# A change to a kernel

A Trainium2 kernel in Tile. Each change is traced through the code before it is run; then its result is given, and at the end why.

## The inputs

From the reference program:

~~~python
D_MODEL = 1024
BATCH = 1
SEQ = 256
DEPTH = 2
GRID_W = 64
CTX_LEN = 256
N_HEADS = 8
N_KV_HEADS = 2
HEAD_DIM = 128
Q_PER_KV = N_HEADS // N_KV_HEADS
ROPE_THETA = 10000.0
Q_BLOCK = 128
GLA_HEADS = 4
GLA_DK = D_MODEL // 2 // GLA_HEADS
GLA_DV = D_MODEL // GLA_HEADS
GLA_RANK = 16
GLA_TAU = 16.0
GLA_CHUNK = 64
CONV_CH = D_MODEL
CONV_WIDTH = 31
D_FF = -(-8 * D_MODEL // (3 * 256)) * 256
ALPHA = (2.0 * DEPTH) ** 0.25
BETA = (8.0 * DEPTH) ** -0.25
NORM_EPS = 1e-6
ATT_Q = N_HEADS * HEAD_DIM
ATT_KV = N_KV_HEADS * HEAD_DIM
GLA_K = GLA_HEADS * GLA_DK
GLA_V = GLA_HEADS * GLA_DV
N_BRANCH = 3
MEM_SPLITS = (ATT_KV, ATT_KV, GLA_K, GLA_V, 2 * GLA_RANK)
REST_SPLITS = (ATT_Q, GLA_K, GLA_V, 2 * CONV_CH, N_BRANCH * D_MODEL)
MEM_COLS = sum(MEM_SPLITS)
IN_COLS = MEM_COLS + sum(REST_SPLITS)
kernel_name = 'hybrid_gla_conformer_gqa_diffusion_trunk'
_drawn_inputs = setup_inputs
def setup_inputs(seed: int = 0) -> dict:
    key = jax.random.key(seed)
    ks = jax.random.split(key, 27)
    def nrm(i, shape, scale):
        return jax.random.normal(ks[i], shape, jnp.float32) * scale
    D = D_MODEL
    L = DEPTH
    return {
        'x': nrm(0, (BATCH, SEQ, D), 1.0),
        'c': nrm(1, (BATCH, D), 1.0),
        'ctx': nrm(2, (BATCH, CTX_LEN, D), 1.0),
        'c_ctx': nrm(3, (D,), 1.0),
        'w_ada': nrm(4, (L, D, 6 * D), 0.3 * D ** -0.5),
        'b_ada': nrm(5, (L, 6 * D), 0.02),
        'w_in': nrm(6, (L, D, IN_COLS), D ** -0.5),
        'q_norm': 1.0 + nrm(7, (L, HEAD_DIM), 0.02),
        'k_norm': 1.0 + nrm(8, (L, HEAD_DIM), 0.02),
        'w_att_o': nrm(9, (L, ATT_Q, D), ATT_Q ** -0.5),
        'gla_w_a2': nrm(10, (L, 2, GLA_RANK, GLA_K), GLA_RANK ** -0.5),
        'gla_b_a': nrm(11, (L, 2, GLA_K), 0.5),
        'gla_norm': 1.0 + nrm(12, (L, GLA_DV), 0.02),
        'w_gla_o': nrm(13, (L, GLA_V, D), GLA_V ** -0.5),
        'conv_w_dw': nrm(14, (L, CONV_WIDTH, 1, CONV_CH), CONV_WIDTH ** -0.5),
        'conv_b_dw': nrm(15, (L, CONV_CH), 0.02),
        'conv_ln_g': 1.0 + nrm(16, (L, CONV_CH), 0.02),
        'conv_ln_b': nrm(17, (L, CONV_CH), 0.02),
        'w_conv_o': nrm(18, (L, CONV_CH, D), CONV_CH ** -0.5),
        'w_out': nrm(19, (L, D, D), BETA * D ** -0.5),
        'ln1_g': 1.0 + nrm(20, (L, D), 0.02),
        'ln1_b': nrm(21, (L, D), 0.02),
        'w_ff_gate': nrm(22, (L, D, D_FF), D ** -0.5),
        'w_ff_up': nrm(23, (L, D, D_FF), D ** -0.5),
        'w_ff_down': nrm(24, (L, D_FF, D), BETA * D_FF ** -0.5),
        'ln2_g': 1.0 + nrm(25, (L, D), 0.02),
        'ln2_b': nrm(26, (L, D), 0.02),
    }
def setup_inputs(seed=0):
    import zlib
    import numpy as np
    out = dict(_drawn_inputs(seed))
    spreads = {}
    factors = {'ctx': 8.0,
     'c_ctx': 8.0,
     'b_ada': 6.691,
     'q_norm': 8.0,
     'k_norm': 8.0,
     'w_att_o': 7.242,
     'gla_w_a2': 8.0,
     'gla_b_a': 8.0,
     'gla_norm': 28.108,
     'conv_b_dw': 8.0,
     'conv_ln_g': 29.324,
     'conv_ln_b': 28.357}
    for name, (base, spread) in spreads.items():
        noise = np.random.default_rng([zlib.crc32(name.encode()), seed]).standard_normal(out[name].shape)
        drawn = base * np.exp(spread * noise) if base else spread * noise
        out[name] = jnp.asarray(drawn.astype(out[name].dtype))
    for name, factor in factors.items():
        out[name] = (out[name] * factor).astype(out[name].dtype)
    return out
~~~

## The kernel

This version passes the check below. Parts that the changes do not touch are left out, as marked.

~~~python
import math
import numpy as np
import concourse.bacc as bacc
import concourse.bass as bass
import concourse.tile as tile
from concourse import mybir
from concourse.bass_utils import run_bass_kernel_spmd
from concourse.masks import make_identity
# ... lines 9 to 14 stand in the diff
DEPTH = 2
D = 1024
KC = 8
# ... lines 18 to 20 left out
CW = 31
DFF = 2816
FC = DFF // 128
# ... lines 24 to 30 stand in the diff
FM_KG, FM_QG, FM_R, FM_GA, FM_GG, FM_GATE = 0, 4, 8, 16, 24, 32
C_TAP, C_CB, C_CG, C_CBETA, C_BA, C_GN, C_QN, C_KN, NCOL = 0, 248, 256, 264, 272, 280, 282, 283, 284
# ... lines 33 to 44 stand in the diff
        return f"{s}_{self.n}"
    def T(self, tag, shape, dt=F32, name=None):
        return self.pool.tile(shape, dt, tag=tag, bufs=self.BUFS[tag], name=self.nm(name or tag))
    def PS(self, tag, shape=(128, 512)):
# ... lines 49 to 68 stand in the diff
            nc.gpsimd.tensor_scalar(out=t[:, :n], in0=in_, scalar1=mul, scalar2=add, op0=ALU.mult, op1=ALU.add)
        nc.gpsimd.tensor_tensor(out=out, in0=t[:, :n], in1=self.mhalf.to_broadcast([128, n]), op=ALU.pow)
    def split(self, hi, lo, src, eng=None):
        nc = self.nc
        nc.scalar.activation(out=hi, in_=src, func=AF.Copy)
        (eng or nc.vector).tensor_tensor(out=lo, in0=src, in1=hi.bitcast(F32), op=ALU.subtract)
    def wload(self, src, n=1024):
        nc, tc = self.nc, self.tc
        with tc.high_priority(offset=3000):
            raw = self.T("raw", [128, 1024])
            nc.sync.dma_start(out=raw[:, :n], in_=src)
            hi = self.T("whi", [128, 1024], F32R)
# ... lines 81 to 89 stand in the diff
    def fm(self, src, ps, mov, m=128):
        hi, lo = self.wload(src, KC * m)
        for k in range(KC):
            s = slice(k * m, (k + 1) * m)
            self.mm3(ps, (hi[:, s], lo[:, s]), mov[k], k == 0, k == KC - 1)
    def tm(self, srcs, stat, tiles, ncol=512, pss=None):
        pss = [self.PS("mm") for _ in tiles]
        nk = 2 * len(srcs)
        for j, src in enumerate(srcs):
            hi, lo = self.wload(src, 2 * ncol)
            for i, t in enumerate(tiles):
                for kk in range(2):
# ... lines 102 to 108 stand in the diff
                    mm(o, xl, hi[:, s], start=False, stop=(k == nk - 1))
            self.step()
        return pss
    def consts(self):
        nc, I, cp = self.nc, self.I, self.cpool
# ... lines 114 to 116 left out
        self.ident = C("ident", [128, 128])
# ... lines 118 to 129 left out
        nc, I = self.nc, self.I
# ... lines 131 to 133 left out
    def layer_consts(self, l):
        nc, I = self.nc, self.I
        cols = self.cpool.tile([128, NCOL], F32, tag="cols", bufs=1, name=self.nm("cols"))
        nc.sync.dma_start(out=cols, in_=I["cols"][l])
        half = self.T("half", [128, NCOL])
        nc.vector.tensor_scalar(out=half, in0=cols, scalar1=0.5, scalar2=None, op0=ALU.mult)
# ... lines 140 to 157 stand in the diff
    def ada_gen(self, l, r, res):
        nc, I = self.nc, self.I
        ps = self.PS("mm")
        for k in range(KC):
            for hf in range(2):
                raw = self.T("raw", [128, 1024])
                c0 = r * 2048 + hf * 1024
                nc.sync.dma_start(out=raw, in_=I["w_ada"][l, k * 128:(k + 1) * 128, c0:c0 + 1024])
                for g in range(2):
                    gg = 2 * hf + g
# ... lines 168 to 176 stand in the diff
            nc.tensor.transpose(tr[:, t, :], m[:, t * 128:(t + 1) * 128], self.ident)
        mc = self.T("mc", [128, 32], name="modcol")
# ... lines 179 to 182 left out
        if r == 0:
            for s in range(2):
                nc.vector.tensor_scalar(out=mc[:, s * 16 + 8:s * 16 + 16], in0=mc[:, s * 16 + 8:s * 16 + 16],
                                        scalar1=1.0, scalar2=None, op0=ALU.add)
        if r == 2:
# ... lines 188 to 203 stand in the diff
        nc.vector.bn_aggr(out=mv, in_=st)
        rs = self.T("sm", [128, 1])
        self.rstd(rs, mv[:, 1:2], None, EPS, 1)
        return mv, rs
    def modulate(self, xn, s, shc, scc, h, col):
        nc = self.nc
        for k2 in range(0, KC, 2):
# ... lines 211 to 215 left out
            for kk in range(2):
# ... lines 217 to 222 left out
                nc.vector.tensor_scalar(out=t, in0=tr[:, kk, :], scalar1=scc[:, k:k + 1], scalar2=shc[:, k:k + 1],
                                        op0=ALU.mult, op1=ALU.add)
                nc.vector.tensor_tensor(out=lo[:, a], in0=t, in1=hi[:, a].bitcast(F32), op=ALU.subtract)
# ... lines 226 to 234 stand in the diff
        nc.scalar.activation(out=self.v[:, t, :], in_=ps[:, 256:512], func=AF.Copy)
        kn = self.T("h1", [128, 2, 128], name="kn")
# ... lines 237 to 272 stand in the diff
            nc.tensor.transpose(tr[:, h, :], qr[:, h, :], self.ident)
        qT = self.T("qt", [128, 4, 128], name="qT")
        nc.scalar.activation(out=qT, in_=tr, func=AF.Copy, scale=1.0 if rope else self.col[:, C_QN:C_QN + 1])
        self.qT[(t, n)] = (qT, sc)
    def attend(self, st, n, oa, ntok):
        nc = self.nc
        ko = 0 if st == 0 else 256
        nk = 512 - ko
# ... lines 281 to 287 stand in the diff
                ps = self.PS("sd")
                nc.tensor.matmul(ps[:, :nk], qT[:, hh, :], self.kT[:, n, ko:512], start=True, stop=True)
                mx = self.T("sm", [128, 1])
                nc.vector.tensor_reduce(out=mx, in_=ps[:, :nk], op=ALU.max, axis=AX.X)
# ... lines 292 to 298 stand in the diff
                ri = self.T("sm", [128, 1])
                nc.vector.reciprocal(out=ri, in_=sm)
                nc.vector.tensor_scalar(out=P[:, :nk], in0=P[:, :nk], scalar1=ri, scalar2=None, op0=ALU.mult)
# ... lines 302 to 326 stand in the diff
                nc.vector.tensor_scalar(out=sums[s][:, d, 0:256], in0=ps[:, s * 256:(s + 1) * 256], scalar1=b,
                                        scalar2=0.0, op0=ALU.add, op1=ALU.min)
# ... lines 329 to 339 left out
    def gla_head(self, h, kq, vg, og, last):
# ... lines 341 to 344 left out
        X, at = {}, {}
        order = (1, 0)
# ... lines 347 to 399 left out
        S = {}
        for s in order:
            need = [(0, 0), (1, 1)] if s == 0 else [(0, 0), (0, 1), (1, 1), (1, 0)]
# ... lines 403 to 409 stand in the diff
                before[(0, 0)], before[(1, 1)] = S[0], S[1]
            for r in range(len(need) // 2):
                up = self.PS("sd", (128, 2, 256))
                for d in range(2):
# ... lines 414 to 420 stand in the diff
                    else:
                        e = E[s][:, d, NSUM - 2 + c:NSUM - 1 + c]
# ... lines 423 to 456 left out
    def conv_gen(self, ys, grp, ntok, hl):
        nc = self.nc
        cpg = 512 // ntok
        y = ys[grp]
        for ci in range(cpg):
            k = grp * cpg + ci
            tap = lambda t: self.hcol[:, C_TAP + k * CW + t:C_TAP + k * CW + t + 1]
            cb = self.col[:, C_CB + k:C_CB + k + 1]
# ... lines 465 to 481 stand in the diff
                nc.gpsimd.tensor_tensor(out=self.csum_v(ntok), in0=self.csum_v(ntok), in1=yv, op=ALU.add)
            yield
    def csum_v(self, ntok):
        return self.csum.rearrange("p (s t) -> p s t", t=256)[:, :ntok // 256, :]
    def conv_fin(self, ys, ntok, hl):
        nc = self.nc
        cpg = 512 // ntok
        ng = KC // cpg
        pm = self.PS("sd")
# ... lines 491 to 503 stand in the diff
                nc.gpsimd.tensor_copy(av, sq)
            else:
# ... lines 506 to 509 left out
        for t in range(nt):
            nc.tensor.matmul(pv[:, t:t + 1], acc[:, t * 128:(t + 1) * 128], self.onecol, start=True, stop=True)
        var = self.T("sm", [128, 4])
# ... lines 513 to 519 stand in the diff
        pr = self.PS("sd")
        for t in range(nt):
# ... lines 522 to 563 stand in the diff
                                    op0=ALU.subtract, op1=ALU.mult)
            nc.vector.tensor_tensor(out=u[n], in0=u[n], in1=ln[0][:, a], op=ALU.mult)
            nc.vector.tensor_tensor(out=u[n], in0=u[n], in1=ln[1][:, a], op=ALU.add)
            nc.sync.dma_start(out=xdst[t][:, a], in_=u[n])
            if nxt is not None:
                nc.vector.bn_stats(out=st[:, n, :], in_=u[n])
# ... lines 570 to 602 stand in the diff
            mv, rs = self.stats(st)
            for n in range(2):
                nc.vector.tensor_scalar(out=x[n], in0=x[n], scalar1=mv[:, 0:1], scalar2=rs, op0=ALU.subtract,
                                        op1=ALU.mult)
            xn[t] = x
            if t == 1:
# ... lines 609 to 614 stand in the diff
        mgd = [tc.dram_tile([8, 128, 512], F32, name=f"mgd{i}") for i in range(2 * DEPTH)]
        xsrc = I["x"]
# ... lines 617 to 619 left out
    def layer(self, l, xn, mod, x0, x1, x2, mgd):
        nc, tc, I = self.nc, self.tc, self.I
        last = l == DEPTH - 1
        tiles = [0, 1] if last else [0, 1, 2, 3]
        ntok = 128 * len(tiles)
        cpg = 512 // ntok
        ng = KC // cpg
# ... lines 627 to 629 left out
        def step(n=1):
            if ada:
                try:
                    next(ada[0])
                except StopIteration:
                    ada.pop(0)
            self.step(n)
        def movs(units):
# ... lines 638 to 655 stand in the diff
        stat = lambda t, k: (h[k][0][:, t * 128:(t + 1) * 128], h[k][1][:, t * 128:(t + 1) * 128])
# ... lines 657 to 676 stand in the diff
        for t in range(4):
            self.k_proc(t, pss[t], t < 2)
        pg = self.PS("mm")
# ... lines 680 to 700 stand in the diff
            self.fm(I["wfm"][l, FM_KG + hd], ps, h)
            for s in range(2):
                nc.scalar.activation(out=kq[s][:, 0, :], in_=ps[:, s * 256:(s + 1) * 256], func=AF.Copy)
            step()
            ps = self.PS("mm")
            self.fm(I["wfm"][l, FM_QG + hd], ps[:, :ntok], hx)
            for s in range(ntok // 256):
# ... lines 708 to 714 stand in the diff
                    o = pss[t][:, :256]
                    for kk in range(4):
                        k = 4 * j + kk
                        s = slice(kk * 256, (kk + 1) * 256)
                        xh, xl = stat(t, k)
                        mm(o, xh, hi[:, s], start=(k == 0), stop=False)
                        mm(o, xh, lo[:, s], start=False, stop=False)
                        mm(o, xl, hi[:, s], start=False, stop=(k == KC - 1))
                step()
# ... lines 724 to 747 stand in the diff
                if i < 2:
                    nc.sync.dma_start(out=mgd[i][g], in_=p)
                else:
                    hi, lo = pair()
                    self.split(hi, lo, p)
                    out.append((hi, lo))
            return out
# ... lines 755 to 769 stand in the diff
        finish([fin])
        branch(1, hl_cv, 2, None)
# ... lines 772 to 778 stand in the diff
        finish(heads)
        while ada:
            step()
# ... lines 782 to 788 stand in the diff
            hi, lo = pair()
            self.split(hi, lo, th)
            ogs.append((hi, lo))
        mg = branch(2, ogs, 1, sg)
        def tok(units):
            def f(t, k):
# ... lines 795 to 807 stand in the diff
        mov = movs(h2)
# ... lines 809 to 837 stand in the diff
    row = (t // 64).astype(np.float32)
# ... lines 839 to 842 left out
    ce = np.repeat(c, 2, axis=1)
    se = np.stack([s, -s], axis=-1).reshape(256, 128)
    cs = np.stack([ce, se], axis=1).reshape(2, 128, 2, 128)
# ... lines 846 to 851 left out
def pack(x, c, ctx, c_ctx, w_ada, b_ada, w_in, q_norm, k_norm, w_att_o, gla_w_a2, gla_b_a, gla_norm, w_gla_o,
         conv_w_dw, conv_b_dw, conv_ln_g, conv_ln_b, w_conv_o, w_out, ln1_g, ln1_b, w_ff_gate, w_ff_up, w_ff_down,
         ln2_g, ln2_b):
    L = DEPTH
# ... lines 856 to 870 left out
    w2 = np.zeros((L, 4, 32, 2, 128), np.float32)
# ... lines 872 to 889 left out
def kernel(**inputs):
    arrays = pack(**{k: np.asarray(v) for k, v in inputs.items()})
    nc = bacc.Bacc("TRN2", target_bir_lowering=False, num_devices=1)
    I = {k: nc.dram_tensor("in_" + k, a.shape, mybir.dt.from_np(a.dtype), kind="ExternalInput").ap()
         for k, a in arrays.items()}
    O = {"out": nc.dram_tensor("out_x", (2, 128, D), F32, kind="ExternalOutput").ap()}
    with tile.TileContext(nc) as tc:
        with tc.tile_pool(name="cp", bufs=1) as cpool, tc.tile_pool(name="sb", bufs=1) as pool, \
                tc.tile_pool(name="ps", bufs=1, space=bass.MemoryType.PSUM) as psum:
# ... lines 899 to 901 left out
~~~

## The check

Each version is built for the chip and then run in the instruction-level simulator with its race detector on. The run must end, and the outputs must be finite and agree with the reference within bounds. A version can fail by a data race, a semaphore race, a deadlock, NaN or inf, wrong values, a read of memory that it has not written, or a refusal by the build. The simulator fills memory that was never written with NaN and refuses most reads of bytes that still belong to an earlier tile. Tile gives a tile its slot at its first write; tiles of one tag take their slots in the order in which the code first writes them, while other ready work may be reordered; a deadlock over slots is found when the kernel is built. The race detector takes semaphore waits and drains, with what follows from them, as order. Queue order serves between TensorE's matmuls and transposes, except in the row-tile case below; on another engine it does not order a compute instruction's write after an earlier compute instruction's read, whatever the distance. It also counts as data races, when nothing orders them, two engines on one PSUM bank and 32-partition quadrant, reads included; two matmuls from different row tiles of one tiling mode into one bank and quadrant; and two Pool instructions in which different Q7 cores both read or both write the same 16 partitions, the cores being counted from each operand's start partition. A wait on an engine's compute instruction covers its earlier compute instructions. Most reads of SBUF or PSUM bytes last written under another tensor's name are refused, padding included.

## Change 1, to the kernel above

~~~diff
--- before.py
+++ after.py
@@ -9,6 +9,7 @@
 F32 = mybir.dt.float32
 F32R = mybir.dt.float32r
 U8 = mybir.dt.uint8
+BF16 = mybir.dt.bfloat16
 AF = mybir.ActivationFunctionType
 ALU = mybir.AluOpType
 AX = mybir.AxisListType
@@ -24,7 +25,8 @@
 ALPHA = (2.0 * DEPTH) ** 0.25
 EPS = 1e-6
 QSCALE = 128 ** -0.5
-CONV_LAG = (1000, 1000)
+CONV_LAG = (2500, 2500)
+NX_GLU, NX_FF = 2, 3
 LEVELS = (1, 2, 4, 8, 16, 32, 64)
 OFF = {1: 0, 2: 256, 4: 384, 8: 448, 16: 480, 32: 496, 64: 504, 128: 508}
 NSUM = 510
@@ -33,12 +35,16 @@
 def cap(t, off, dims):
     a = t[:]
     return bass.AP(tensor=a.tensor, offset=a.offset + off, ap=[list(a.ap[0])] + [list(d) for d in dims])
+def win(y, sel, off):
+    return cap(y, sel.start * 271 + off, [[271, sel.stop - sel.start], [1, 256]])
 class Trunk:
-    BUFS = dict(hl=32, y=8, qt=8, kv=2, g=8, raw=3, whi=3, wlo=2, t2=6, h1=7, t4=4, sm=18, mod=2, mc=4, half=1, w2=1, cacc=1)
+    BUFS = dict(hl=32, y=8, qt=8, kv=2, g=6, raw=3, whi=3, wlo=2, t4=4, tA=3, tB=5, pt=2, S=4, h1=4, sm=32, st=6,
+                mc=3, half=1, cacc=1, jk=1)
     def __init__(self, nc, tc, I, O, pool, psum, cpool):
         self.nc, self.tc, self.I, self.O = nc, tc, I, O
         self.pool, self.psum, self.cpool = pool, psum, cpool
         self.n = 0
+        self.fenced = self.lastmm = None
         self.bg = []
     def nm(self, s):
         self.n += 1
@@ -49,20 +55,14 @@
         return self.psum.tile(list(shape), F32, tag=tag, bufs=dict(mm=4, tr=2, sd=2)[tag], name=self.nm(tag))
     def step(self, n=1):
         for _ in range(n):
-            if not self.bg:
-                return
-            g = self.bg.pop(0)
-            try:
-                next(g)
-                self.bg.insert(0, g)
-            except StopIteration:
-                pass
-    def drain(self, until=None):
-        while self.bg and (until is None or until in self.bg):
-            self.step()
+            for g in self.bg[:2]:
+                try:
+                    next(g)
+                except StopIteration:
+                    self.bg.remove(g)
     def rstd(self, out, in_, mul, add, n):
         nc = self.nc
-        t = self.T("sm", [128, 8])
+        t = self.T("sm", [128, 4])
         if mul is None:
             nc.gpsimd.tensor_scalar(out=t[:, :n], in0=in_, scalar1=add, scalar2=None, op0=ALU.add)
         else:
@@ -81,9 +81,18 @@
             lo = self.T("wlo", [128, 1024], F32R)
             self.split(hi[:, :n], lo[:, :n], raw[:, :n])
         return hi, lo
+    def mm(self, *a, **k):
+        i = self.nc.tensor.matmul(*a, **k)
+        if self.fenced is not None:
+            self.tc.add_manual_dep(i.ins, self.fenced, mybir.DependencyInfo(
+                mybir.DependencyClass.NoSync, mybir.DependencyReason.DATA), reason="order")
+            self.fenced = None
+        self.lastmm = i.ins.name
+    def fence(self):
+        self.fenced = self.lastmm
     def mm3(self, ps, w, xs, first, last):
         (wh, wl), (xh, xl) = w, xs
-        mm = self.nc.tensor.matmul
+        mm = self.mm
         mm(ps, wh, xh, start=first, stop=False)
         mm(ps, wh, xl, start=False, stop=False)
         mm(ps, wl, xh, start=False, stop=last)
@@ -102,7 +111,7 @@
                     k = 2 * j + kk
                     s = slice(kk * ncol, (kk + 1) * ncol)
                     xh, xl = stat(t, k)
-                    mm = self.nc.tensor.matmul
+                    mm = self.mm
                     o = pss[i][:, :ncol]
                     mm(o, xh, hi[:, s], start=(k == 0), stop=False)
                     mm(o, xh, lo[:, s], start=False, stop=False)
@@ -140,18 +149,18 @@
         self.col, self.hcol = cols, half
         qk = self.T("h1", [128, 2, 128], name="qk")
         nc.sync.dma_start(out=qk, in_=I["qknorm"][l].unsqueeze(0).to_broadcast([128, 2, 128]))
-        cs = self.T("t2", [128, 2, 2, 128], name="cs")
+        cs = self.T("tB", [128, 2, 2, 128], name="cs")
         nc.sync.dma_start(out=cs, in_=I["cossin"])
-        self.rope = self.T("t4", [128, 2, 2, 2, 128], name="rope")
+        self.rope = [self.T("tA", [128, 2, 2, 128], name="rope") for _ in range(2)]
         for w in range(2):
             for t in range(2):
-                nc.gpsimd.tensor_tensor(out=self.rope[:, w, t], in0=cs[:, t],
+                nc.gpsimd.tensor_tensor(out=self.rope[w][:, t], in0=cs[:, t],
                                         in1=qk[:, w:w + 1, :].to_broadcast([128, 2, 128]), op=ALU.mult)
     def silu_c(self):
         nc = self.nc
-        c = self.T("t2", [128, KC, 32])
+        c = self.T("tB", [128, KC, 32])
         nc.sync.dma_start(out=c, in_=self.I["cc"])
-        t = self.T("t2", [128, KC, 32])
+        t = self.T("tB", [128, KC, 32])
         nc.scalar.activation(out=t, in_=c, func=AF.Tanh, scale=0.5)
         nc.vector.tensor_scalar(out=t, in0=t, scalar1=0.5, scalar2=0.5, op0=ALU.mult, op1=ALU.add)
         nc.vector.tensor_tensor(out=self.sc, in0=t, in1=c, op=ALU.mult)
@@ -168,9 +177,9 @@
                     nc.tensor.matmul(ps[32 * gg:32 * gg + 32, :], self.sc[:, k, :], raw[:, g * 512:(g + 1) * 512],
                                      start=(k == 0), stop=(k == KC - 1))
             yield
-        b = self.T("t2", [128, 512])
+        b = self.T("tB", [128, 512])
         nc.sync.dma_start(out=b, in_=I["b_ada"][l, r])
-        m = self.T("mod", [128, 512])
+        m = self.T("tB", [128, 512])
         nc.vector.tensor_tensor(out=m, in0=ps, in1=b, op=ALU.add)
         tr = self.PS("tr", (128, 4, 128))
         for t in range(4):
@@ -188,16 +197,13 @@
             for s in range(2):
                 nc.vector.tensor_scalar(out=mc[:, s * 16:s * 16 + 8], in0=mc[:, s * 16:s * 16 + 8],
                                         scalar1=1.0, scalar2=None, op0=ALU.add)
-        res[(l, r)] = (m, mc)
+        if r:
+            for s in range(2):
+                for n in range(2):
+                    row = 32 * (n + 2 * (r - 1)) + 16 * s
+                    nc.sync.dma_start(out=self.grow[2 * l + r - 1][s:s + 1, n * 512:(n + 1) * 512], in_=m[row:row + 1, :])
+        res[(l, r)] = mc
         yield
-    def brow(self, m, s, g, tag):
-        nc = self.nc
-        row = 32 * g + 16 * s
-        ps = self.PS("sd")
-        nc.tensor.matmul(ps, self.ident[:, row:row + 1].to_broadcast([128, 128]), m, start=True, stop=True)
-        o = self.T(tag, [128, 512], name="brow")
-        nc.scalar.activation(out=o, in_=ps, func=AF.Copy)
-        return o
     def stats(self, st):
         nc = self.nc
         mv = self.T("sm", [128, 2])
@@ -226,9 +232,9 @@
     def k_proc(self, t, ps, rope):
         nc = self.nc
         ss = self.T("sm", [128, 2])
-        jk = self.T("h1", [128, 256], name="junk")
         for v in range(2):
-            nc.scalar.activation(out=jk[:, v * 128:(v + 1) * 128], in_=ps[:, v * 128:(v + 1) * 128], func=AF.Square,
+            jk = self.T("jk", [128, 128], BF16)
+            nc.scalar.activation(out=jk, in_=ps[:, v * 128:(v + 1) * 128], func=AF.Square,
                                  accum_out=ss[:, v:v + 1])
         rk = self.T("sm", [128, 2])
         self.rstd(rk, ss, 1.0 / HD, EPS, 2)
@@ -237,36 +243,34 @@
         nc.vector.tensor_tensor(out=kn, in0=ps[:, :256].rearrange("p (v d) -> p v d", v=2),
                                 in1=rk.unsqueeze(2).to_broadcast([128, 2, 128]), op=ALU.mult)
         if rope:
-            kn = self.roped(kn, self.rope[:, 1, t], 2, nc.gpsimd)
+            kr = self.T("h1", [128, 2, 128], name="kr")
+            self.roped(kn, kr, self.rope[1][:, t], 2, nc.gpsimd)
+            kn = kr
         tr = self.PS("tr", (128, 2, 128))
         for v in range(2):
             nc.tensor.transpose(tr[:, v, :], kn[:, v, :], self.ident)
         nc.scalar.activation(out=self.kT[:, :, t * 128:(t + 1) * 128], in_=tr, func=AF.Copy,
                              scale=1.0 if rope else self.col[:, C_KN:C_KN + 1])
-    def roped(self, x, ce, n, eng):
-        c = self.T("t2" if n > 2 else "h1", [128, n, 128], name="ropec")
-        s = self.T("t2" if n > 2 else "h1", [128, n, 128], name="ropes")
-        eng.tensor_tensor(out=c, in0=x, in1=ce[:, 0:1, :].to_broadcast([128, n, 128]), op=ALU.mult)
-        eng.tensor_tensor(out=s, in0=x, in1=ce[:, 1:2, :].to_broadcast([128, n, 128]), op=ALU.mult)
-        sw = s.rearrange("p n (i two) -> p n i two", two=2)
+    def roped(self, x, c, tab, n, eng):
+        eng.tensor_tensor(out=c, in0=x, in1=tab[:, 0:1, :].to_broadcast([128, n, 128]), op=ALU.mult)
+        eng.tensor_tensor(out=x, in0=x, in1=tab[:, 1:2, :].to_broadcast([128, n, 128]), op=ALU.mult)
+        sw = x.rearrange("p n (i two) -> p n i two", two=2)
         cw = c.rearrange("p n (i two) -> p n i two", two=2)
-        eng.tensor_tensor(out=cw[:, :, :, 0], in0=cw[:, :, :, 0], in1=sw[:, :, :, 1], op=ALU.add)
-        eng.tensor_tensor(out=cw[:, :, :, 1], in0=cw[:, :, :, 1], in1=sw[:, :, :, 0], op=ALU.add)
-        return c
+        eng.tensor_tensor(out=cw, in0=cw, in1=sw[:, :, :, ::-1], op=ALU.add)
     def q_proc(self, t, n, ps, rope):
         nc = self.nc
         ss = self.T("sm", [128, 4])
-        jk = self.T("t2", [128, 512], name="junk")
         for h in range(4):
-            nc.scalar.activation(out=jk[:, h * 128:(h + 1) * 128], in_=ps[:, h * 128:(h + 1) * 128], func=AF.Square,
+            jk = self.T("jk", [128, 128], BF16)
+            nc.scalar.activation(out=jk, in_=ps[:, h * 128:(h + 1) * 128], func=AF.Square,
                                  accum_out=ss[:, h:h + 1])
         sc = self.cpool.tile([128, 4], F32, tag="qsc", bufs=16, name=self.nm("qsc"))
         self.rstd(sc, ss, None, HD * EPS, 4)
         pv = ps.rearrange("p (h d) -> p h d", h=4)
+        qr = self.T("tB", [128, 4, 128], name="qr")
         if rope:
-            qr = self.roped(pv, self.rope[:, 0, t], 4, nc.vector)
+            self.roped(pv, qr, self.rope[0][:, t], 4, nc.vector)
         else:
-            qr = self.T("t2", [128, 4, 128], name="qr")
             nc.scalar.activation(out=qr, in_=pv, func=AF.Copy)
         tr = self.PS("tr", (128, 4, 128))
         for h in range(4):
@@ -281,7 +285,6 @@
         nkc = nk // 128
         for hh in range(4):
             h = 4 * n + hh
-            pt = self.T("t4", [128, 4, 2, 128], name="pt")
             for tt in range(2):
                 t = 2 * st + tt
                 qT, sc = self.qT[(t, n)]
@@ -292,7 +295,7 @@
                 nb = self.T("sm", [128, 1])
                 nc.vector.scalar_tensor_tensor(out=nb, in0=mx, scalar=-1.0, in1=sc[:, hh:hh + 1],
                                                op0=ALU.mult, op1=ALU.mult)
-                P = self.T("t2", [128, 512], name="P")
+                P = self.T("tA", [128, 512], name="P")
                 sm = self.T("sm", [128, 1])
                 nc.scalar.activation(out=P[:, :nk], in_=ps[:, :nk], func=AF.Exp, scale=sc[:, hh:hh + 1], bias=nb,
                                      accum_out=sm)
@@ -302,25 +305,26 @@
                 tr = self.PS("tr", (128, 4, 128))
                 for c in range(nkc):
                     nc.tensor.transpose(tr[:, c, :], P[:, c * 128:(c + 1) * 128], self.ident)
-                nc.scalar.activation(out=pt[:, :nkc, tt, :], in_=tr[:, :nkc, :], func=AF.Copy)
-            po = self.PS("sd")
-            for c in range(nkc):
-                nc.tensor.matmul(po[:, :256], self.v[:, ko // 128 + c, n * 128:(n + 1) * 128],
-                                 pt[:, c].rearrange("p t q -> p (t q)"), start=(c == 0), stop=(c == nkc - 1))
-            cpg = 512 // ntok
-            hi, lo = oa[h // cpg]
-            a = slice((h % cpg) * 256 + st * 256, (h % cpg) * 256 + st * 256 + 256)
-            self.split(hi[:, a], lo[:, a], po[:, :256])
+                pt = self.T("pt", [128, 4, 128], name="pt")
+                nc.scalar.activation(out=pt[:, :nkc], in_=tr[:, :nkc, :], func=AF.Copy)
+                po = self.PS("sd", (128, 128))
+                for c in range(nkc):
+                    nc.tensor.matmul(po, self.v[:, ko // 128 + c, n * 128:(n + 1) * 128],
+                                     pt[:, c, :], start=(c == 0), stop=(c == nkc - 1))
+                cpg = 512 // ntok
+                hi, lo = oa[h // cpg]
+                a = (h % cpg) * 256 + t * 128
+                self.split(hi[:, a:a + 128], lo[:, a:a + 128], po)
             yield
     def gla_prep(self, h):
         nc = self.nc
         ea = self.T("t4", [128, 2, 512], name="ea")
         sums = [self.T("t4", [128, 2, NSUM], name="sums") for _ in range(2)]
-        w2 = self.T("w2", [32, 2, 128])
-        nc.sync.dma_start(out=w2, in_=self.I["w2"][self.l, h])
+        w2 = self.T("h1", [128, 2, 128], name="w2")
+        nc.sync.dma_start(out=w2[:32], in_=self.I["w2"][self.l, h])
         for d in range(2):
             ps = self.PS("sd")
-            nc.tensor.matmul(ps, w2[:, d, :], self.glrT, start=True, stop=True)
+            nc.tensor.matmul(ps, w2[:32, d, :], self.glrT, start=True, stop=True)
             b = self.col[:, C_BA + d * 4 + h:C_BA + d * 4 + h + 1]
             nc.scalar.activation(out=ea[:, d, :], in_=ps, func=AF.Abs, bias=b)
             for s in range(2):
@@ -403,7 +407,7 @@
             tr = self.PS("tr", (128, 4, 128))
             for i, (d, c) in enumerate(need):
                 nc.tensor.transpose(tr[:, i, :], X[s][:, 1 + 2 * d, c * 128:(c + 1) * 128], self.ident)
-            kt = self.T("t2", [128, 4, 128], name="kt")
+            kt = self.T("tB", [128, 4, 128], name="kt")
             nc.scalar.activation(out=kt[:, :len(need)], in_=tr[:, :len(need)], func=AF.Copy)
             before = {}
             if s == 0:
@@ -414,7 +418,7 @@
                     i = r if d == 0 else len(need) // 2 + r
                     c = need[i][1]
                     nc.tensor.matmul(up[:, d, :], kt[:, i, :], vg[s][:, c, :], start=True, stop=True)
-                    new = self.T("h1", [128, 256], name="S")
+                    new = self.T("S", [128, 256], name="S")
                     old = before.get((d, c))
                     if old is None:
                         nc.scalar.activation(out=new, in_=up[:, d, :], func=AF.Copy)
@@ -465,17 +469,16 @@
             sel = slice(0, 2) if cpg == 1 else slice(ci, ci + 1)
             n = 2 if cpg == 1 else 1
             acc = self.T("cacc", [128, n, 256], name="acc")
-            nc.vector.tensor_scalar(out=acc, in0=y[:, sel, 0:256], scalar1=tap(0), scalar2=cb,
+            nc.vector.tensor_scalar(out=acc, in0=win(y, sel, 0), scalar1=tap(0), scalar2=cb,
                                     op0=ALU.mult, op1=ALU.add)
             order = [t for t in range(1, CW) if t != 15] + [15]
             for i, t in enumerate(order):
-                out = y[:, sel, 15:271] if t == 15 else acc
-                nc.vector.scalar_tensor_tensor(out=out, in0=y[:, sel, t:t + 256], scalar=tap(t), in1=acc,
+                out = win(y, sel, 15) if t == 15 else acc
+                nc.vector.scalar_tensor_tensor(out=out, in0=win(y, sel, t), scalar=tap(t), in1=acc,
                                                op0=ALU.mult, op1=ALU.add)
                 if i % 8 == 7:
                     yield
-            yc = y[:, sel, 15:271]
-            yv = yc
+            yv = win(y, sel, 15)
             if k == 0:
                 nc.gpsimd.tensor_copy(self.csum_v(ntok), yv)
             else:
@@ -491,13 +494,13 @@
         nc.tensor.matmul(pm[:, :ntok], self.onesD, self.csum[:, :ntok], start=True, stop=True)
         nt = ntok // 128
         pv = self.PS("sd")
-        acc = self.T("t2", [128, 512], name="sqsum")
+        acc = self.csum
         for g in range(ng):
-            yv = ys[g][:, :, 15:271]
+            yv = win(ys[g], slice(0, 2), 15)
             mean = pm.rearrange("p (s t) -> p s t", t=256) if cpg == 1 else \
                 pm[:, :256].unsqueeze(1).to_broadcast([128, 2, 256])
             nc.vector.tensor_tensor(out=yv, in0=yv, in1=mean, op=ALU.subtract)
-            sq = self.T("t2", [128, 2, 256], name="sq")
+            sq = self.T("tB", [128, 2, 256], name="sq")
             nc.scalar.activation(out=sq, in_=yv, func=AF.Square)
             av = acc.rearrange("p (s t) -> p s t", t=256)
             if g == 0:
@@ -513,7 +516,7 @@
         nc.vector.tensor_copy(var[:, :nt], pv[:, :nt])
         rs = self.T("sm", [128, 4])
         self.rstd(rs[:, :nt], var[:, :nt], None, EPS, nt)
-        dg = self.T("t2", [128, 4, 128], name="dg")
+        dg = self.T("tB", [128, 4, 128], name="dg")
         for t in range(nt):
             nc.vector.tensor_scalar(out=dg[:, t, :], in0=self.ident, scalar1=rs[:, t:t + 1], scalar2=float(D),
                                     op0=ALU.mult, op1=ALU.mult)
@@ -522,42 +525,41 @@
             nc.tensor.matmul(pr[:, t * 128:(t + 1) * 128], self.onesD, dg[:, t, :], start=True, stop=True)
         yield
         for g in range(ng):
-            yv = ys[g][:, :, 15:271]
+            yv = win(ys[g], slice(0, 2), 15)
             r = pr.rearrange("p (s t) -> p s t", t=256) if cpg == 1 else \
                 pr[:, :256].unsqueeze(1).to_broadcast([128, 2, 256])
             nc.vector.tensor_tensor(out=yv, in0=yv, in1=r, op=ALU.mult)
-            u = self.T("t2", [128, 2, 256], name="u")
-            for ci in range(cpg):
-                k = g * cpg + ci
-                sel = slice(0, 2) if cpg == 1 else slice(ci, ci + 1)
-                nc.scalar.activation(out=u[:, sel], in_=yv[:, sel], func=AF.Identity,
-                                     scale=self.hcol[:, C_CG + k:C_CG + k + 1],
-                                     bias=self.hcol[:, C_CBETA + k:C_CBETA + k + 1])
-            th = self.T("t2", [128, 2, 256], name="th")
-            nc.scalar.activation(out=th, in_=u, func=AF.Tanh)
-            nc.vector.scalar_tensor_tensor(out=u, in0=th, scalar=1.0, in1=u, op0=ALU.add, op1=ALU.mult)
+            th = self.T("tA", [128, 2, 256], name="th")
+            for out, func in ((th, AF.Tanh), (yv, AF.Identity)):
+                for ci in range(cpg):
+                    k = g * cpg + ci
+                    sel = slice(0, 2) if cpg == 1 else slice(ci, ci + 1)
+                    nc.scalar.activation(out=out[:, sel], in_=yv[:, sel], func=func,
+                                         scale=self.hcol[:, C_CG + k:C_CG + k + 1],
+                                         bias=self.hcol[:, C_CBETA + k:C_CBETA + k + 1])
+            nc.vector.scalar_tensor_tensor(out=yv, in0=th, scalar=1.0, in1=yv, op0=ALU.add, op1=ALU.mult)
             hi = self.T("hl", [128, 512], F32R, name="cvh")
             lo = self.T("hl", [128, 512], F32R, name="cvl")
-            self.split(hi, lo, u.rearrange("p s t -> p (s t)"))
+            self.split(hi.rearrange("p (s t) -> p s t", t=256), lo.rearrange("p (s t) -> p s t", t=256), yv)
             hl.append((hi, lo))
             yield
     def post_load(self, t, xsrc):
         u = [self.T("hl", [128, 512], name="u") for _ in range(2)]
         for n in range(2):
             self.nc.sync.dma_start(out=u[n], in_=xsrc[t][:, n * 512:(n + 1) * 512])
-        return u, self.T("sm", [128, 2, 6])
+        return u, self.T("st", [128, 2, 6])
     def post_a(self, us, n, ps, fs, gate):
         nc = self.nc
         u, st = us
-        t1 = self.T("t2", [128, 512], name="pt1")
-        nc.vector.scalar_tensor_tensor(out=t1, in0=ps, scalar=fs, in1=gate[n], op0=ALU.mult, op1=ALU.mult)
+        t1 = self.T("tB", [128, 512], name="pt1")
+        nc.vector.scalar_tensor_tensor(out=t1, in0=ps, scalar=fs, in1=gate[:, n * 512:(n + 1) * 512], op0=ALU.mult, op1=ALU.mult)
         nc.vector.scalar_tensor_tensor(out=u[n], in0=u[n], scalar=ALPHA, in1=t1, op0=ALU.mult, op1=ALU.add)
         nc.vector.bn_stats(out=st[:, n, :], in_=u[n])
     def post_b(self, t, us, ln, xdst, nxt):
         nc = self.nc
         u, st = us
         mv, rs = self.stats(st)
-        st = self.T("sm", [128, 2, 6])
+        st = self.T("st", [128, 2, 6])
         for n in range(2):
             a = slice(n * 512, (n + 1) * 512)
             nc.vector.tensor_scalar(out=u[n], in0=u[n], scalar1=mv[:, 0:1], scalar2=rs,
@@ -570,33 +572,36 @@
         if nxt is None:
             return
         mv, rs = self.stats(st)
-        xn = [self.T("t2", [128, 512], name="xn") for _ in range(2)]
+        xn = [self.T("tB", [128, 512], name="xn") for _ in range(2)]
         for n in range(2):
             nc.vector.tensor_scalar(out=xn[n], in0=u[n], scalar1=mv[:, 0:1], scalar2=rs,
                                     op0=ALU.subtract, op1=ALU.mult)
         nxt[t] = xn
-    def out_phase(self, srcs, stat, tiles, fs, m, grp, l, lni, xsrc, xdst, nxt):
+    def out_phase(self, srcs, stat, tiles, fs, l, lni, xsrc, xdst, nxt):
         nc, I = self.nc, self.I
-        gate = {s: [self.brow(m, s, grp + n, "t2") for n in range(2)] for s in range(len(tiles) // 2)}
         ln = []
         for i in range(2):
             b = self.T("t4", [128, 1024], name="lnb")
             nc.sync.dma_start(out=b, in_=I["lnrows"][l, 2 * lni + i].unsqueeze(0).to_broadcast([128, 1024]))
             ln.append(b)
-        us = {t: self.post_load(t, xsrc) for t in tiles}
-        for n in range(2):
-            pss = self.tm(srcs[n], stat, tiles)
-            for i, t in enumerate(tiles):
-                self.post_a(us[t], n, pss[i], fs, gate[t // 2])
-                if n == 1:
-                    self.post_b(t, us[t], ln, xdst, nxt)
+        for st in range(len(tiles) // 2):
+            ts = tiles[2 * st:2 * st + 2]
+            gate = self.T("t4", [128, 1024], name="gate")
+            nc.sync.dma_start(out=gate, in_=self.grow[2 * l + lni][st:st + 1, :].to_broadcast([128, 1024]))
+            us = {t: self.post_load(t, xsrc) for t in ts}
+            for n in range(2):
+                pss = self.tm(srcs[n], stat, ts)
+                for i, t in enumerate(ts):
+                    self.post_a(us[t], n, pss[i], fs, gate)
+                    if n == 1:
+                        self.post_b(t, us[t], ln, xdst, nxt)
     def run(self):
         nc, tc, I, O = self.nc, self.tc, self.I, self.O
         self.consts()
         xn = {}
         for t in range(4):
             x = [self.T("hl", [128, 512], name="x0") for _ in range(2)]
-            st = self.T("sm", [128, 2, 6])
+            st = self.T("st", [128, 2, 6])
             for n in range(2):
                 nc.sync.dma_start(out=x[n], in_=I["x"][t][:, n * 512:(n + 1) * 512])
                 nc.vector.bn_stats(out=st[:, n, :], in_=x[n])
@@ -609,6 +614,7 @@
                 self.silu_c()
                 self.load_consts()
         mod = {}
+        self.grow = [tc.dram_tile([2, 1024], F32, name=f"grow{i}") for i in range(2 * DEPTH)]
         for _ in self.ada_gen(0, 0, mod):
             pass
         res = [tc.dram_tile([4, 128, 1024], F32, name=f"res{i}") for i in range(2 * DEPTH - 1)] + [O["out"]]
@@ -638,18 +644,34 @@
             return [(units[k // cpg][0][:, (k % cpg) * ntok:(k % cpg + 1) * ntok],
                      units[k // cpg][1][:, (k % cpg) * ntok:(k % cpg + 1) * ntok])
                     for k in range(len(units) * cpg)]
-        def group(src, g, mov, n=1):
+        def group(src, g, mov, sl=None):
             ps = self.PS("mm")
             for ci in range(cpg):
-                self.fm(src(g * cpg + ci), ps[:, ci * ntok:(ci + 1) * ntok], mov)
-                step(n)
+                if sl is None:
+                    self.fm(src(g * cpg + ci), ps[:, ci * ntok:(ci + 1) * ntok], mov)
+                else:
+                    self.fm(src(g * cpg + ci), ps[:, sl], [(a[:, sl], b[:, sl]) for a, b in mov])
+                step()
             return ps
+        def staged(first, total, prep, body):
+            if last:
+                prep(0)
+                for g in range(total):
+                    body(g, slice(0, 512), None)
+                return
+            for st in range(2):
+                prep(st)
+                for g in range(first):
+                    sl = slice(st * 256, st * 256 + 256)
+                    body(g, sl, sl)
+            for g in range(first, total):
+                body(g, slice(0, 512), None)
         def pair(tag="hl"):
             return self.T(tag, [128, 512], F32R, name="hi"), self.T(tag, [128, 512], F32R, name="lo")
         wfm = lambda base: (lambda c: I["wfm"][l, base + c])
         h = [pair() for _ in range(KC)]
-        _, mc = mod.pop((l, 0))
-        for s in range(2):
+        mc = mod.pop((l, 0))
+        def prep1(s):
             self.modulate([xn.pop(2 * s), xn.pop(2 * s + 1)], s, mc[:, s * 16:s * 16 + 8],
                           mc[:, s * 16 + 8:s * 16 + 16], lambda k: h[k], lambda k: s * 256)
         hx = [(a[:, :ntok], b[:, :ntok]) for a, b in h]
@@ -657,20 +679,26 @@
         ys = []
         hl_cv = []
         self.csum = self.cpool.tile([128, 512], F32, tag="csum", bufs=1, name=self.nm("csum"))
-        for g in range(ng):
-            pg = group(wfm(FM_GG), g, hx)
-            th = self.T("t2", [128, 2, 256], name="gth")
-            nc.scalar.activation(out=th, in_=pg.rearrange("p (s t) -> p s t", t=256), func=AF.Tanh, scale=0.5)
-            pa = group(wfm(FM_GA), g, hx)
-            y = self.T("y", [128, 2, 286], name="y")
-            nc.gpsimd.memset(y[:, :, 0:15], 0.0)
-            nc.gpsimd.memset(y[:, :, 271:286], 0.0)
-            nc.vector.scalar_tensor_tensor(out=y[:, :, 15:271], in0=th, scalar=1.0,
-                                           in1=pa.rearrange("p (s t) -> p s t", t=256), op0=ALU.add, op1=ALU.mult)
-            ys.append(y)
-            with tc.high_priority(offset=-CONV_LAG[l]):
-                for _ in self.conv_gen(ys, g, ntok, hl_cv):
-                    pass
+        def glu(g, sl, only):
+            pg = group(wfm(FM_GG), g, hx, only)
+            ss = slice(sl.start // 256, sl.stop // 256)
+            v = lambda t: t.rearrange("p (s t) -> p s t", t=256)[:, ss, :]
+            th = self.T("tA", [128, 512], name="gth")
+            nc.scalar.activation(out=th[:, sl], in_=pg[:, sl], func=AF.Tanh, scale=0.5)
+            pa = group(wfm(FM_GA), g, hx, only)
+            if len(ys) <= g:
+                y = self.T("y", [128, 557], name="y")
+                nc.gpsimd.memset(cap(y, 0, [[271, 3], [1, 15]]), 0.0)
+                ys.append(y)
+            nc.vector.scalar_tensor_tensor(out=win(ys[g], ss, 15), in0=v(th), scalar=1.0, in1=v(pa),
+                                           op0=ALU.add, op1=ALU.mult)
+            if sl.stop == 512:
+                with tc.high_priority(offset=-CONV_LAG[l]):
+                    for _ in self.conv_gen(ys, g, ntok, hl_cv):
+                        pass
+        staged(NX_GLU, ng, prep1, glu)
+        if last:
+            prep1(1)
         self.kT = self.T("kv", [128, 2, 512], name="kT")
         self.v = self.T("kv", [128, 4, 256], name="v")
         pss = self.tm([I["wkv"][l, j] for j in range(4)], stat, [0, 1, 2, 3])
@@ -680,21 +708,10 @@
         self.fm(I["wglr"][l], pg[:32, :], h, m=32)
         self.glrT = self.cpool.tile([32, 512], F32, tag="glrT", bufs=1, name=self.nm("glrT"))
         nc.scalar.activation(out=self.glrT, in_=pg[:32, :], func=AF.Copy)
-        self.qT = {}
-        oa = [pair() for _ in range(ng)]
-        attn = []
-        for n in range(2):
-            pss = self.tm([I["wq"][l, n, j] for j in range(4)], stat, tiles)
-            for i, t in enumerate(tiles):
-                self.q_proc(t, n, pss[i], t < 2)
-            for st in range(ntok // 256):
-                a = self.attend(st, n, oa, ntok)
-                self.bg.insert(len(attn), a)
-                attn.append(a)
-            attn = [a for a in attn if a in self.bg]
         og = [self.T("qt", [128, 512], name="og") for _ in range(ng)]
         heads = []
         def gla_in(hd):
+            self.fence()
             kq = [self.T("g", [128, 2, 256], name="kq") for s in range(2)]
             vg = [self.T("g", [128, 2, 256], name="vg") for s in range(2)]
             ps = self.PS("mm")
@@ -708,7 +725,7 @@
                 nc.scalar.activation(out=kq[s][:, 1, :], in_=ps[:, s * 256:(s + 1) * 256], func=AF.Copy, scale=QSCALE)
             step()
             pss = [self.PS("mm") for _ in range(4)]
-            mm = nc.tensor.matmul
+            mm = self.mm
             for j in range(2):
                 hi, lo = self.wload(I["wvg"][l, hd, j])
                 for t in range(4):
@@ -724,24 +741,37 @@
             for t in range(4):
                 nc.scalar.activation(out=vg[t // 2][:, t % 2, :], in_=pss[t][:, :256], func=AF.Copy)
             g = self.gla_head(hd, kq, vg, og, last)
-            pos = len([a for a in attn + heads if a in self.bg])
-            self.bg.insert(pos, g)
+            self.bg.append(g)
             heads.append(g)
-        def branch(i, src, wy, gates):
+        attn = []
+        gla_in(0)
+        self.qT = {}
+        oa = [pair() for _ in range(ng)]
+        for n in range(2):
+            pss = self.tm([I["wq"][l, n, j] for j in range(4)], stat, tiles)
+            for i, t in enumerate(tiles):
+                self.q_proc(t, n, pss[i], t < 2)
+            for st in range(ntok // 256):
+                a = self.attend(st, n, oa, ntok)
+                self.bg.append(a)
+                attn.append(a)
+        def branch(i, src, wy, gates, mid=None):
             mov = movs(src)
             out = []
             for g in range(ng):
+                if mid and g == ng // 2:
+                    mid()
                 if gates is None:
                     pg = group(wfm(FM_GATE + 8 * (0, 2, 1)[i]), g, hx)
-                    th = self.T("t2", [128, 512], name="tg")
+                    th = self.T("tA", [128, 512], name="tg")
                     nc.scalar.activation(out=th, in_=pg, func=AF.Tanh, scale=0.5)
                 else:
                     th = gates[g]
                 if i:
-                    old = self.T("t2", [128, 512], name="mgold")
+                    old = self.T("pt", [128, 512], name="mgold")
                     nc.sync.dma_start(out=old, in_=mgd[i - 1][g])
                 py = group(lambda c: I["wbr"][l, wy, c], g, mov)
-                p = self.T("t2", [128, 512], name="mgp")
+                p = self.T("tB", [128, 512], name="mgp")
                 nc.vector.scalar_tensor_tensor(out=p, in0=th, scalar=1.0, in1=py, op0=ALU.add, op1=ALU.mult)
                 if i:
                     nc.gpsimd.tensor_tensor(out=p, in0=p, in1=old, op=ALU.add)
@@ -755,15 +785,15 @@
         def finish(gens):
             while any(g in self.bg for g in gens):
                 self.step()
-        gla_in(0)
         gla_in(1)
         finish(attn)
         ada.append(self.ada_gen(l, 1, mod))
         fin = self.conv_fin(ys, ntok, hl_cv)
         self.bg.append(fin)
-        branch(0, oa, 0, None)
-        finish(heads[:1])
-        gla_in(2)
+        def mid():
+            finish(heads[:1])
+            gla_in(2)
+        branch(0, oa, 0, None, mid)
         finish(heads[:2])
         gla_in(3)
         ada.append(self.ada_gen(l, 2, mod))
@@ -772,7 +802,7 @@
         sg = []
         for g in range(ng):
             pg = group(wfm(FM_GATE + 8), g, hx)
-            th = self.T("y", [128, 2, 286], name="sg")
+            th = self.T("y", [128, 557], name="sg")
             tv = cap(th, 0, [[1, 512]])
             nc.scalar.activation(out=tv, in_=pg, func=AF.Tanh, scale=0.5)
             sg.append(tv)
@@ -782,7 +812,7 @@
         ogs = []
         for g in range(ng):
             pr = group(wfm(FM_R), g, hx)
-            th = self.T("t2", [128, 512], name="rth")
+            th = self.T("tA", [128, 512], name="rth")
             nc.scalar.activation(out=th, in_=pr, func=AF.Tanh, scale=0.5)
             nc.vector.scalar_tensor_tensor(out=th, in0=th, scalar=1.0, in1=pr, op0=ALU.add, op1=ALU.mult)
             nc.vector.tensor_tensor(out=th, in0=th, in1=og[g], op=ALU.mult)
@@ -795,13 +825,12 @@
                 o = (k % cpg) * ntok + t * 128
                 return units[k // cpg][0][:, o:o + 128], units[k // cpg][1][:, o:o + 128]
             return f
-        m, mc = mod.pop((l, 1))
-        m2, mc2 = mod.pop((l, 2))
+        mc, mc2 = mod.pop((l, 1)), mod.pop((l, 2))
         xm = {}
-        self.out_phase([[I["wout"][l, n, j] for j in range(4)] for n in range(2)], tok(mg), tiles, 0.5, m, 0, l, 0,
+        self.out_phase([[I["wout"][l, n, j] for j in range(4)] for n in range(2)], tok(mg), tiles, 0.5, l, 0,
                        x0, x1, xm)
         h2 = [pair() for _ in range(ng)]
-        for s in range(ntok // 256):
+        def prep2(s):
             self.modulate([xm.pop(2 * s), xm.pop(2 * s + 1)], s, mc[:, s * 16 + 8:s * 16 + 16],
                           mc2[:, s * 16:s * 16 + 8], lambda k: h2[k // cpg],
                           lambda k: (k % cpg) * ntok + s * 256)
@@ -809,29 +838,35 @@
         if not last:
             ada.append(self.ada_gen(l + 1, 0, mod))
         act = []
-        for g in range(FC // cpg):
-            pg = group(lambda c: I["wff"][l, 0, c], g, mov)
-            th = self.T("t2", [128, 512], name="fth")
-            nc.scalar.activation(out=th, in_=pg, func=AF.Tanh, scale=0.5)
-            nc.vector.scalar_tensor_tensor(out=th, in0=th, scalar=1.0, in1=pg, op0=ALU.add, op1=ALU.mult)
-            pu = group(lambda c: I["wff"][l, 1, c], g, mov)
-            nc.vector.tensor_tensor(out=th, in0=th, in1=pu, op=ALU.mult)
-            if g < 8:
-                hi, lo = pair("hl")
-            elif g < 12:
-                hi, lo = (cap(x, 0, [[1, 512]]) for x in (self.T("y", [128, 2, 286], F32R), self.T("y", [128, 2, 286], F32R)))
-            elif g < 16:
-                hi, lo = pair("qt")
-            elif g < 18:
-                x = self.T("kv", [128, 2, 512], F32R)
-                hi, lo = x[:, 0, :], x[:, 1, :]
-            else:
-                hi, lo = pair("g")
-            self.split(hi, lo, th)
-            act.append((hi, lo))
+        def ffn(g, sl, only):
+            pg = group(lambda c: I["wff"][l, 0, c], g, mov, only)
+            th = self.T("tA", [128, 512], name="fth")
+            nc.scalar.activation(out=th[:, sl], in_=pg[:, sl], func=AF.Tanh, scale=0.5)
+            nc.vector.scalar_tensor_tensor(out=th[:, sl], in0=th[:, sl], scalar=1.0, in1=pg[:, sl], op0=ALU.add,
+                                           op1=ALU.mult)
+            pu = group(lambda c: I["wff"][l, 1, c], g, mov, only)
+            nc.vector.tensor_tensor(out=th[:, sl], in0=th[:, sl], in1=pu[:, sl], op=ALU.mult)
+            if len(act) <= g:
+                if g < 8:
+                    act.append(pair("hl"))
+                elif g < 12:
+                    act.append(tuple(cap(self.T("y", [128, 557], F32R), 0, [[1, 512]]) for _ in range(2)))
+                elif g < 16:
+                    act.append(pair("qt"))
+                elif g < 18:
+                    x = self.T("kv", [128, 2, 512], F32R)
+                    act.append((x[:, 0, :], x[:, 1, :]))
+                elif g < 21:
+                    act.append(pair("g"))
+                else:
+                    x = self.T("t4", [128, 2, 512], F32R)
+                    act.append((x[:, 0, :], x[:, 1, :]))
+            hi, lo = act[g]
+            self.split(hi[:, sl], lo[:, sl], th[:, sl])
+        staged(NX_FF, FC // cpg, prep2, ffn)
         while ada:
             step()
-        self.out_phase([[I["wdown"][l, n, j] for j in range(FC // 2)] for n in range(2)], tok(act), tiles, 0.5, m2, 2,
+        self.out_phase([[I["wdown"][l, n, j] for j in range(FC // 2)] for n in range(2)], tok(act), tiles, 0.5,
                        l, 1, x1, x2, None if last else xn)
 def rope_tables():
     t = np.arange(256)
~~~

### Trace

1. The hunks in order.
- Constants: `BF16`, `CONV_LAG` 2500, `NX_GLU, NX_FF = 2, 3`.
- `win`, and `BUFS` with `g` 8→6, `t2` and `mod` replaced by `tA=3`, `tB=5`, `pt=2`, `S=4`, `st=6`, `jk=1`. `h1` 7→4, `sm` 18→32, `mc` 4→3.
- `step` advances `bg[:2]`; `rstd` scratch becomes 4 wide.
- `mm`/`fence` add a NoSync edge on TensorE.
- `layer_consts`: `cs` in `tB`, two `rope` tiles in `tA`.
- `ada_gen`: gate rows go to the DRAM tiles `grow`; `brow` is gone.
- `k_proc`, `q_proc`, `roped`: bf16 junk, in-place product, reversed read.
- `attend`: one `pt` and `po` per token tile. `gla_prep`: `w2` in `h1`. States in `S`.
- Conv: 557-wide `y`, `csum` reused, Tanh and Identity taken from `yv`.
- `out_phase`: by stream, gates loaded from DRAM.
- `layer`: `staged`, `glu`, `ffn`, an earlier `gla_in(0)`, and `mid`.

2. Does SBUF grow? Bytes per partition, rounding to 32.
- New: hl 65536, y 8×2240=17920, qt 16384, kv 8192, g 12288, raw 12288, whi 12288, wlo 8192, t4 16384, tA 6144, tB 10240, pt, S and h1 12288, sm 1024, st 384, mc 384, half 1152, cacc 2048, jk 256. The sum is 203392.
- Old: hl 65536, y 8×2304=18432, qt 16384, kv 8192, g 16384, raw and whi 24576, wlo 8192, t2 12288, h1 7168, t4 16384, sm 18×64=1152, mod 4096, mc 512, half 1152, w2 1024, cacc 2048. The sum is 203520.
The new total is 128 bytes smaller and the constant pool gains no printed tile, so space closes.

3. `y` layout. Pads are `[[271, 3], [1, 15]]`: 0–14, 271–285, 542–556. Data `win(.., 15)` covers 15–270 and 286–541. Tap 0 of segment 1 reads 271–526, tap 30 of segment 0 reads 30–285, and tap 30 of segment 1 reads 301–556. All are written. The in-place store happens only at the last tap, 15, and covers data alone, so the shared pad survives for the other segment. With `cpg` = 2, channel 0's in-place store leaves 271–285 intact for channel 1.

4. `staged`, layer 0. `prep(0)` fills columns 0–255 of `h`; g = 0, 1 use `ps[:, 0:256]`; `prep(1)` follows, then g = 0, 1 on 256–511, then g = 2..7 in full. Each half has a fresh PSUM tile and only `[:, sl]` is read. `conv_gen` starts only with `if sl.stop == 512`. In the last layer `prep(0)` feeds the 256-wide `hx`, and `prep1(1)` precedes the k/v products that read all four tiles. In `ffn`, `len(act) <= g` allocates once and both halves are written before the down product.

5. `roped` on q writes `x`, which is PSUM, from VectorE in fp32. The Trainium skill's PSUM page allows VectorE 4-byte writes and at most one PSUM tensor input. Inputs are PSUM × SBUF table, then SBUF `cw` + PSUM `sw`: one each. `sw[:, :, :, ::-1]` gives c0+s1 and c1+s0, as the old pair of adds did. The Square reads come earlier and Tile tracks that overwrite. For k the engine is Pool, on an SBUF tile with equal start partitions.

6. Gate rows. `row = 32 * (n + 2 * (r - 1)) + 16 * s`: r=1, n=1, s=1 gives 48, the old `32*g+16*s` with g=1; r=2, n=0 gives 64, the old group 2. Index `2l + r - 1` is read back as `2l + lni`. Both rows are written before `while ada` ends ahead of the out phase. The DRAM tile carries the dependency.

7. Does `xn` in `tB` deadlock? Layer 0's out phase makes 8 `xn` tiles in 5 slots. Tiles 0 and 1 hold four; `xn[2][0]` takes the fifth and `xn[2][1]` waits for `modulate` of stream 0, coded later. That call needs `hl` for `h2`. The stream-1 matmuls of `out_phase` do not wait on `xn`, so `mg`'s 16 slots come free and `h2` fits. The scratch lines of `modulate` are left out; being unchanged they cannot name `tB` or `tA`, which did not exist. At the layer boundary `cs` in `tB` queues behind `xn[3]`, and `qk` holds one of four `h1`, but `modulate` reads neither `cs` nor `rope`. No cycle appears.

8. `mm` has 4 banks and `gla_in` holds four at once in `pss`. Can `ada_gen`'s bank be held inside `mid`? Before `mid`, layer 0 makes 4×2 group steps, and the last layer 2×2×2: eight in each, tracing all eight k trips. `finish` uses `self.step`, which does not move `ada`. In `gla_in(2)` the first `step()` traces the ninth, reading `ps` into `m`, before `pss` is written. The bank is released.

9. `g` = 6 with four tiles per head. `gla_in(1)` takes two free slots for `kq` and needs two from head 0. Head 0 leads `bg` through 8 `tm` steps, and `kq` is an early input. At `gla_in(2)` head 0 is finished by `finish(heads[:1])`. Head 1 must have traced far enough to release two without a `tB` or `tA` tile queued behind branch 0's `p`, which waits on `mm`. The readers of `kq` and the yields of `gla_head` are left out, so this stays a possible deadlock without a shown cycle.

10. Two heads side by side share `S=4` and `t4=4`. Close interleaving could cross-block them. Printed order keeps head 0 well ahead, since head 1 is appended behind the attends. Not decidable further here.

11. `qt` = 8: eight `qT` and eight `og`. Before `q_proc` of n=1, `tm`'s four steps trace all four trips of the first attend, releasing two `qT`. Even with head 0's two `og` written, the live count is 2+2+4=8.

12. `tA` = 3 with two ropes held while `gth` cycles through the third; `gth`, `P` and others are each released by their own consumers. In `conv_fin`, `th` is released by the product before `cvh` waits for `hl`, so waiting for `oa` holds no `tA`.

13. `csum` as accumulator: the `pm` matmul reads it, then `tensor_copy(av, sq)` overwrites it, ordered by Tile. All 512 columns are written. Tanh from `yv` with the same scale and bias, then Identity in place, gives the old `u` and `th`.

14. `attend`: column `(h % cpg) * 256 + t * 128` equals the old `st*256 + tt*128`. `po` is one PSUM bank. The junk tile is bf16 in SBUF while `accum_out` stays fp32 in `ss`. `w2[:32]` is the only part written and the only part read.

15. The fence edge points the first later matmul at an earlier traced matmul on the same engine, so it closes no loop by itself. FF g=21 takes one `t4`; two `lnb` and one gate fill the rest, and the second gate waits for the first.

16. Weighing: no fault is certain. The only open risk is a slot deadlock in the GLA heads from steps 9 and 10. The riskiest new access is the 557-wide shared-pad `y`, closed by the pad memset `[[271, 3], [1, 15]]`. The forecast is a pass, with deadlock as the alternative.

Verdict before the run: it passes the check (chance of passing: 77 in 100).

### Result

The version passed the check.

## Why change 1 passed

A near version deadlocked:

~~~text
DeadlockException: Deadlock detected!
Tile y_2161_10374 (needed by I-10375, InstMemset from kernel.py::694) is waiting for a slot of tag 'y' of pool 'sb' (bufs=8); all of that tag's slots are held by y_1769_8288, y_1770_8289, y_1780_8358, y_1781_8359, y_1791_8428, y_1792_8429, y_1802_8498, y_1803_8499.
Tile lnb_1914_9205 (needed by I-9206, InstDMACopy from kernel.py::590) is waiting for a slot of tag 't4' of pool 'sb' (bufs=4); all of that tag's slots are held by gate_1911_9199, gate_1912_9201, lnb_1913_9203, t4_1910_9196.
[cut]
~~~

From that version to this one:

~~~diff
--- before.py
+++ after.py
@@ -580,9 +580,4 @@
     def out_phase(self, srcs, stat, tiles, fs, l, lni, xsrc, xdst, nxt):
         nc, I = self.nc, self.I
-        gate = []
-        for s in range(len(tiles) // 2):
-            b = self.T("t4", [128, 1024], name="gate")
-            nc.sync.dma_start(out=b, in_=self.grow[2 * l + lni][s:s + 1, :].to_broadcast([128, 1024]))
-            gate.append(b)
         ln = []
         for i in range(2):
@@ -592,9 +587,11 @@
         for st in range(len(tiles) // 2):
             ts = tiles[2 * st:2 * st + 2]
+            gate = self.T("t4", [128, 1024], name="gate")
+            nc.sync.dma_start(out=gate, in_=self.grow[2 * l + lni][st:st + 1, :].to_broadcast([128, 1024]))
             us = {t: self.post_load(t, xsrc) for t in ts}
             for n in range(2):
                 pss = self.tm(srcs[n], stat, ts)
                 for i, t in enumerate(ts):
-                    self.post_a(us[t], n, pss[i], fs, gate[st])
+                    self.post_a(us[t], n, pss[i], fs, gate)
                     if n == 1:
                         self.post_b(t, us[t], ln, xdst, nxt)
~~~

The tightest place is tag `t4` in the feed-forward `out_phase` of layer 0. `ffn` puts g = 21 in one of four `t4` slots, and every down product reads it. The passing code first writes both `lnb`, then one `gate`: 1 + 2 + 1 = 4. The `gate = self.T("t4", ...)` line inside `for st` makes stream 1's gate the only waiter, and stream 0 needs nothing from it.

The near version wrote two gates before the `lnb` tiles. Its message shows two gates, one `lnb` and `t4_1910_9196` holding `t4`, with the second `lnb` waiting.

The likely cycle, since the message is cut, runs as follows. `post_b` of tile 0 needs `ln[1]`, so its `xn` in `tB` cannot be written. Tile 1's `pt1` for n = 1 is later in `tB`, so its `mm` bank stays held. Stream 1 needs four more banks with three left, so tile 3's n = 1 product never starts and keeps reading `act`. The held `y` tiles, also `act`, fit that.

The deciding rule, that one tag's tiles are first written in code order, comes from the stated check; the slot holders come from the message.

On a chip. No chip run of this version is shown, and a pass in the simulator leaves that open.

The trace in hindsight. The forecast was right. Step 15 holds the deciding count, one `act` tile, two `lnb` and one gate, with the second gate waiting for the first. It did not ask whether the first gate's release depends on the second, nor follow `xn`, `pt1` and the `mm` banks. Step 16 then named the `y` pad as the riskiest access, so the tight spot was counted but not weighed. Step 7 rightly kept the stream-1 products free of `xn`, but left out the `pt1` tiles that share `tB`.

Steps 9 and 10 rested on the left-out body of `gla_head`, and step 11 partly did. The pass settles their doubt for this build: six `g` slots, four `S` and four `t4` do not deadlock.

To carry over. When a spilled activation shares a tag with the tiles of the phase that consumes it, count the slots in first-write order and check that every tile needed before the activation's last read gets a slot without waiting for that activation. Include the PSUM banks held behind a later tile of another tag.
